# A change to a kernel

A Trainium2 kernel in raw Bass. Each change is traced through the code before it is run; then its result is given, and at the end why.

## The inputs

From the reference program:

~~~python
D_MODEL = 1024
BATCH = 1
SEQ = 512
DEPTH = 2
HEAD_DIM = 64
GROUP_HEADS = 4
GROUP_WIDTH = GROUP_HEADS * HEAD_DIM
N_GROUPS = 4
MIX_WIDTH = N_GROUPS * GROUP_WIDTH
BLOCK = 128
NEG_INF = -1e30
FOX_H = GROUP_HEADS
FOX_BIAS_INIT = 3.0
MLA_H = GROUP_HEADS
MLA_Q_RANK = D_MODEL // 4
MLA_KV_RANK = D_MODEL // 8
MLA_NOPE = HEAD_DIM
MLA_ROPE = HEAD_DIM // 2
MLA_V = HEAD_DIM
ROPE_THETA = 10000.0
SB_H = GROUP_HEADS
SWA_H = GROUP_HEADS
SWA_KV_H = 2
WINDOW = 128
D_FF = ((8 * D_MODEL + 767) // 768) * 256
ALPHA = (2.0 * DEPTH) ** 0.25
BETA = (8.0 * DEPTH) ** -0.25
SPLIT_SIZES = (
    FOX_H * HEAD_DIM, FOX_H * HEAD_DIM, FOX_H * HEAD_DIM, FOX_H,
    MLA_Q_RANK, MLA_KV_RANK, MLA_ROPE,
    SB_H * HEAD_DIM, SB_H * HEAD_DIM, SB_H * HEAD_DIM,
    SWA_H * HEAD_DIM, SWA_KV_H * HEAD_DIM, SWA_KV_H * HEAD_DIM,
)
IN_WIDTH = sum(SPLIT_SIZES)
MIX_WIDTH_2 = D_MODEL
DA_WIDTH = MIX_WIDTH_2 // 2
SC_WIDTH = MIX_WIDTH_2 // 4
DA_HEAD_DIM = 64
Q_BLOCK = 128
def setup_inputs(seed=0):
    out = dict(first_inputs(seed))
    for name, value in second_inputs(seed + 1).items():
        if name != "x":
            out[name + "_2"] = value
    return out
def setup_inputs(seed=0):
    import zlib
    import numpy as np
    out = dict(_drawn_inputs(seed))
    spreads = {}
    factors = {'fox_b_f': 26.392,
     'mla_g_q': 8.0,
     'mla_g_kv': 4.183,
     'swa_sinks': 3.68,
     'mix_g': 2.832,
     'ffn1_norm_2': 4.28,
     'lam_k1_2': 5.857,
     'lam_k2_2': 8.0,
     'subln_gain_2': 20.45,
     'lru_conv_b_2': 13.626,
     'lru_ba_2': 170.939,
     'lru_bx_2': 64.0,
     'ffn2_norm_2': 6.345,
     'final_norm_2': 21.102,
     'mix_norm_2': 3.077,
     'lru_wa_2': 3.109}
    for name, (base, spread) in spreads.items():
        noise = np.random.default_rng([zlib.crc32(name.encode()), seed]).standard_normal(out[name].shape)
        drawn = base * np.exp(spread * noise) if base else spread * noise
        out[name] = __import__('jax').numpy.asarray(drawn.astype(out[name].dtype))
    for name, factor in factors.items():
        out[name] = (out[name] * factor).astype(out[name].dtype)
    return out
~~~

## The kernel

This version passes the check below. Parts that the changes do not touch are left out, as marked.

~~~python
from contextlib import ExitStack, contextmanager
import math
import numpy as np
import concourse.bass as bass
from concourse import mybir
F32 = mybir.dt.float32
F32R = mybir.dt.float32r
ALU = mybir.AluOpType
ACT = mybir.ActivationFunctionType
AX = mybir.AxisListType
P = 128
D = 1024
S = 512
DEPTH = 2
HD = 64
DC = D // P
TT = S // P
FF = 2816
FC = FF // P
NEG = -1e30
ALPHA = (2.0 * DEPTH) ** 0.25
ROPE = 32
BUCKETS = 32
SLOTS = 4
# ... lines 25 to 33 left out
C2 = dict(ffn1=0, mix=8, ffn2=16, sc_w=24, lru_w=30, lru_b=38, ba=40, bx=42, lam=44, subln=46,
          final=47, lq1=55, lk1=56, lq2=57, lk2=58)
N2 = 59
# ... lines 37 to 42 stand in the diff
        self.found = {}
        self.loops = []
# ... lines 45 to 57 left out
        self.total, self.base, self.open, self.events = credit, [], [[]], {}
# ... lines 59 to 65 left out
        for key in mine:
# ... lines 67 to 70 left out
    def done(self, key, n=1):
        assert key not in self.events, (self.name, key)
        self.total += n
        self.events[key] = [self.total, {}]
        self.open[-1].append(key)
        self.counts.found[self.name] = self.events
        return self.sem, n
    def number(self, key, rounds=None):
# ... lines 79 to 86 left out
    def after(self, key, rounds=None):
        return self.sem, self.number(key, rounds)
    def before(self, key):
        return self.sem, self.number(key) - self.credit
    def carried(self, first, again):
        known = self.counts.known
        if not known:
            return self.sem, 1
        (start, _), (later, loops) = known[self.name][first], known[self.name][again]
        name, _, i = self.counts.loops[-1]
        each = loops[name][0]
        assert later == start + each, (self.name, first, again)
        return self.sem, start + i * each
    def slot(self, key, depth):
        if not self.counts.known:
            return 0
        value, loops = self.counts.known[self.name][key]
        assert all(each % depth == 0 for each, _ in loops.values()), (self.name, key, loops)
        return (value - self.credit - 1) % depth
def build(nc, t, known):
    counts = Counts(known)
    loop = counts.loop
    with ExitStack() as ctx:
        def sb(name, shape, dt=F32):
            return ctx.enter_context(nc.sbuf_tensor(name, shape, dt))
        def overlay(*entries):
            with ExitStack() as scope:
                return [scope.enter_context(nc.sbuf_tensor(*entry)) for entry in entries]
# ... lines 115 to 119 left out
        resid = sb("resid", [P, DC, S])
# ... lines 121 to 127 left out
        ones = sb("ones", [P, P])
        zero = sb("zero", [P, 1])
        par1 = sb("par1", [P, N1])
        par2 = sb("par2", [P, N2 + 2])
        small = sb("small", [P, 128])
# ... lines 133 to 144 stand in the diff
         lat_hi, lat_lo) = overlay(
            ("qmix", [P, DC, S], F32), ("fox_k", [P, 2, S], F32), ("fox_v", [P, TT, 256], F32),
            ("sb_k", [P, 2, S], F32), ("sw_v", [P, TT, 384], F32), ("swa_k", [P, S], F32),
# ... lines 148 to 167 left out
        bank_s = [ctx.enter_context(nc.psum_tensor(f"bank_s{i}", [P, S], F32)) for i in range(4)]
        stat_bank = bank_s[3]
# ... lines 170 to 175 left out
        x_in = [signal(f"x_in{c}") for c in range(DC)]
# ... lines 177 to 183 left out
        w_used = signal("w_used", SLOTS)
        sums = signal("sums")
# ... lines 186 to 189 left out
        x_hi = signal("x_hi")
        squared = signal("squared")
        rooted = signal("rooted")
        affine = signal("affine")
        gated = signal("gated")
        act_step = signal("act_step")
        v_read = signal("v_read", 2)
        x_lo = signal("x_lo")
        value = signal("value")
        centered = signal("centered")
        scaled = signal("scaled")
# ... lines 201 to 203 left out
        added = signal("added")
        product = signal("product")
        dve_step = signal("dve_step")
# ... lines 207 to 229 left out
                    pool.wait_ge(w_used.sem, w_split.before(("unit", u))[1])
# ... lines 231 to 236 left out
        def _(pe):
# ... lines 238 to 240 left out
            def v_bank(key):
                pe.wait_ge(*v_read.before(key))
                return bank_v[v_read.slot(key, 2)]
# ... lines 244 to 246 left out
            def unit(key):
                pe.wait_ge(w_split.sem, w_used.number(key))
                return w_used.slot(key, SLOTS)
            def mm3(out, lhs_hi, lhs_lo, rhs_hi, rhs_lo, first, last):
                pe.matmul(out, lhs_hi, rhs_hi, start=first, stop=False)
                pe.matmul(out, lhs_hi, rhs_lo, start=False, stop=False)
                return pe.matmul(out, lhs_lo, rhs_hi, start=False, stop=last)
            def w_tile(u, k, n=P):
                return w_hi[:, u, k * n:(k + 1) * n], w_lo[:, u, k * n:(k + 1) * n]
            def project(key, bank, wait=None, hi=xn_hi, lo=xn_lo):
                u = unit(key)
                b = bank(key)
                for c in range(DC):
                    if wait:
                        pe.wait_ge(*wait(c))
                    mm = mm3(b[:, :], *w_tile(u, c), hi[:, c, :], lo[:, c, :], c == 0, c == DC - 1)
                mm.then_inc(*w_used.done(key))
            def is_split(tag):
                return lambda c: x_lo.after((tag, c))
# ... lines 266 to 279 left out
            def token_sums(key, source, n=0, bank=stat_bank):
                for tile in range(TT):
                    mm = pe.matmul(bank[:, n + tile:n + tile + 1], source[:, tile * P:(tile + 1) * P],
                                   ones[:, 0:1], start=True, stop=True, skip_group_check=True)
                mm.then_inc(*sums.done(key))
            def spread(tag, groups=1):
                for g in range(groups):
                    pe.wait_ge(*diag_ready.after((tag, g)))
                    pe.matmul(bank_s[g][:, :], ones[:, :], diag[:, g * TT:(g + 1) * TT, :], start=True, stop=True
                              ).then_inc(*sums.done((tag, "spread", g)))
            def square_sums(tag, wait=None):
                pe.wait_ge(*(wait or added.after((tag, DC - 1))))
                token_sums((tag, "sum"), work[:, 2, :])
# ... lines 293 to 334 stand in the diff
                b = a_bank(key)
                for j in range(n):
                    mm = pe.transpose(b[:, j * P:(j + 1) * P], source[:, j * P:(j + 1) * P], ident[:, :])
                mm.then_inc(*turned.done(key))
            def attend(items, scores, turn_item, finish, extra=None):
                lag = 3
# ... lines 341 to 442 left out
            for m in range(8):
                b = (v_bank if m % 2 else a_bank)(("t5", m))
                rows = slice(0, BUCKETS + 1)
                pe.matmul(b[:, 0:T5W], rel_hi[rows, m, :], bucket_r[rows, :], start=True, stop=False)
# ... lines 447 to 463 stand in the diff
                    project(("sq", n), a_bank)
                for n in range(2):
                    project(("sk", n), v_bank)
                for n in range(2):
                    project(("wq", n), a_bank)
                banks = [a_bank(("sv", 0)), v_bank(("sv", 1)), a_bank(("sv", 2)), v_bank(("sv", 3))]
                first = w_used.slot(("sv", "unit", 0), SLOTS)
                assert first + 3 <= SLOTS
                rows_hi, rows_lo = (w[:, first:first + 3, :].rearrange("p s c -> p (s c)") for w in (w_hi, w_lo))
                for n, chunks in enumerate(((0, 1), (2, 3, 4), (5, 6, 7))):
                    pe.wait_ge(w_split.sem, w_used.number(("sv", "unit", 0)) + n)
                    for tile in range(TT):
                        cut = slice(tile * P, (tile + 1) * P)
# ... lines 477 to 505 left out
                for n, tiles in enumerate(UV_TILES):
                    b = a_bank(("uv", n))
                    for k, tile in enumerate(tiles):
                        cut = slice(tile * P, (tile + 1) * P)
                        mm = mm3(b[:, k * 256:(k + 1) * 256], lat_hi[:, 2, cut], lat_lo[:, 2, cut],
                                 w_hi[:, u, 256:512], w_lo[:, u, 256:512], True, True)
                    mm.then_inc(*(sums.done(("uv", n)) if n < 2 else w_used.done("ukv")))
                fox()
                mla()
                stick()
# ... lines 516 to 528 stand in the diff
                project(("lg", 0), a_bank, is_split("rms2"))
                square_sums("rms2")
                project(("lg", 1), a_bank)
# ... lines 532 to 572 left out
        def _(act):
            def a_bank(key):
# ... lines 575 to 580 stand in the diff
                act.wait_ge(*dve_step.after((tag, "var")))
                act.activation(small[:, 16:16 + groups * TT], small[:, 0:groups * TT], ACT.Sqrt
                               ).then_inc(*rooted.done(tag))
            def copy_bank(key, ready, out, rows=slice(0, P), n=S, func=ACT.Copy, **kw):
                act.wait_ge(*ready.after(key))
# ... lines 586 to 601 left out
            def gained(tag, column, ready):
                for c in range(DC):
                    ready(c)
                    act.activation(xn_hi[:, c, :], resid[:, c, :], ACT.Copy, scale=par2[:, column + c:column + c + 1]
                                   ).then_inc(*x_hi.done((tag, c)))
# ... lines 607 to 627 stand in the diff
                    act.activation(work[:, k, :], a_bank((tag, gate, k))[:, :], ACT.Silu
                                   ).then_inc(*a_read.done((tag, gate, k)))
                    act.wait_ge(*v_read.after((tag, up, k)))
                    act.activation(h_hi[:, at, :], work[:, 2 + k:3 + k, :], ACT.Copy
                                   ).then_inc(*x_hi.done((tag, h, k)))
# ... lines 633 to 685 left out
            for m in range(0, 8, 2):
                copy_bank(("t5", m), sums, t5_row[:, m, :], n=T5W)
# ... lines 688 to 696 stand in the diff
            act.activation(strict_r[:, :], work[:, 0, P:2 * P], ACT.Copy).then_inc(*act_step.done("strict_r"))
            act.dma_start(par2[:, :], t["par2"][0]).then_inc(*par2_in.done("first", 16))
            with loop(act, "layer1", DEPTH) as l:
# ... lines 700 to 763 left out
                act.wait_ge(*a_read.after("stick"))
                early_squares("swa", 4, qmix[:, 6:8, :])
# ... lines 766 to 776 stand in the diff
                gained("rms2", C2["mix"], lambda c: act.wait_ge(*v_read.after(("ffn1", "down", c))))
                root("rms2", 1)
# ... lines 779 to 846 left out
        def _(dve):
            def v_bank(key):
                return bank_v[v_read.slot(key, 2)]
            def step(ins, key):
                ins.then_inc(*dve_step.done(key))
                dve.wait_ge(*dve_step.after(key))
            def split_lo(tag, c, source, hi=xn_hi, lo=xn_lo):
# ... lines 854 to 859 stand in the diff
                        j = g * TT + tile
                        ins = dve.tensor_scalar(diag[:, j, :], ident[:, :], small[:, column + j:column + j + 1],
                                                None, ALU.mult)
                    ins.then_inc(*diag_ready.done((tag, g)))
            def inverse_root(tag, groups, n, eps, source=stat_bank):
                dve.tensor_scalar(small[:, 0:groups * TT], source[:, 0:groups * TT], 1.0 / n, eps,
                                  ALU.mult, ALU.add).then_inc(*dve_step.done((tag, "var")))
                inverse(tag, groups)
            def add_pair(key, a, b):
                dve.tensor_tensor(a, a, b, ALU.add).then_inc(*added.done(key))
# ... lines 870 to 887 left out
            def accumulate(tag, c, out, chunk, ready=None):
                if c:
                    if ready:
                        dve.wait_ge(*ready)
                    if c > 1:
                        dve.wait_ge(*added.after((tag, c - 1)))
                    dve.tensor_tensor(out, chunk(0) if c == 1 else out, chunk(c), ALU.add).then_inc(*added.done((tag, c)))
# ... lines 895 to 901 left out
            def gained_lo(tag, column, c):
                dve.wait_ge(*x_hi.after((tag, c)))
                dve.scalar_tensor_tensor(out=xn_lo[:, c, :], in0=resid[:, c, :], scalar=par2[:, column + c:column + c + 1],
                                         in1=xn_hi[:, c, :].bitcast(F32), op0=ALU.mult, op1=ALU.subtract
                                         ).then_inc(*x_lo.done((tag, c)))
                sum_squares(tag, c)
            def times_factor(out, signalled, ready, source=None):
                dve.wait_ge(*ready)
# ... lines 910 to 938 stand in the diff
                    dve.wait_ge(*w_used.after((tag, up, k)))
                    dve.tensor_tensor(work[:, 2 + k, :], work[:, k, :], v_bank((tag, up, k))[:, :], ALU.mult
                                      ).then_inc(*v_read.done((tag, up, k)))
                    hidden_lo(tag, k, at, h)
                for k in range(2):
                    hidden(k, slice(k, k + 1), "gate0", "up0", "h0")
                with loop(dve, tag, FC // 2 - 1) as i:
                    for k in range(2):
                        hidden(k, bass.ds(i * 2 + (2 + k), 1), "gate", "up", "h")
# ... lines 948 to 951 left out
            def ffn_scaled(tag, stats):
# ... lines 953 to 962 left out
                for k in range(2):
                    hidden(k, slice(k, k + 1), "gate0", "up0", "h0")
# ... lines 965 to 985 stand in the diff
            heads = [(h, i) for h in range(4) for i in range(TT)]
# ... lines 987 to 1027 left out
            step(dve.tensor_copy(rel_hi[rows, :, :], rel_rows[rows, :, :]), "rel_hi")
            dve.tensor_tensor(rel_lo[rows, :, :], rel_rows[rows, :, :], rel_hi[rows, :, :].bitcast(F32), ALU.subtract
# ... lines 1030 to 1038 stand in the diff
                dve.wait_ge(*w_used.after("kr"))
                b = v_bank("kr")
# ... lines 1041 to 1082 left out
                for r, part in ((0, 2), (64, 3)):
                    dve.tensor_scalar(aug_k[r:r + 4, :], cum[0:4, :], 0.0, 1.0, ALU.mult, ALU.add)
                    dve.tensor_scalar(aug_k[r + 32:r + 36, :], work[0:4, part, :], -1.0, None, ALU.mult)
                    ins = dve.tensor_copy(aug_q[r + 32:r + 36, :, :], one_hot)
                ins.then_inc(*dve_step.done("aug"))
                for n in range(2):
                    keep(("sk", n), w_used, sb_k[:, n, :])
                for tile in (1, 3):
# ... lines 1091 to 1098 stand in the diff
                    b = v_bank(key)
                    dve.tensor_scalar(mla_q[0:HD, h, :], b[0:HD, :], 96.0 ** -0.5, None, ALU.mult
# ... lines 1101 to 1105 left out
                for h in range(4):
                    r = slice(h * ROPE, (h + 1) * ROPE)
                    ins = dve.tensor_tensor(work[64:96, h, :], b[r, :], rope[r, 1, :], ALU.mult)
# ... lines 1109 to 1133 left out
                        "stick")
                early_add("swa")
# ... lines 1136 to 1157 stand in the diff
                ins.then_inc(*dve_step.done("lam_products"))
                factor("rms2")
# ... lines 1160 to 1267 left out
                for c in range(DC):
                    dve.wait_ge(*w_used.after(("wout", c)))
                    dve.tensor_tensor(resid[:, c, :], resid[:, c, :], v_bank(("wout", c))[:, :], ALU.add
                                      ).then_inc(*v_read.done(("wout", c)))
# ... lines 1272 to 1278 stand in the diff
                                         in1=scale_by[:, :], op0=ALU.mult, op1=ALU.mult).then_inc(*scaled.done(("final", c)))
    return counts.found
def _cols_unit(w):
    return w.reshape(DC, P, P).transpose(1, 0, 2).reshape(P, UNIT)
def _proj_units(w):
    return [_cols_unit(w[:, c:c + P]) for c in range(0, w.shape[1], P)]
# ... lines 1285 to 1296 left out
def _units(a):
    half_of = (np.arange(ROPE) + ROPE // 2) % ROPE
    pairs = [0, 2, 1, 3]
    out = []
    for l in range(DEPTH):
        w = a["w_in"][l]
        cut = dict(zip("fq fk fv fg cq ckv kr sq sk sv wq wk wv".split(), np.split(
            w, np.cumsum([256, 256, 256, 4, 256, 128, 32, 256, 256, 256, 256, 128]), axis=1)))
        first = np.zeros((D, P), np.float32)
        first[:, 0:4] = cut["fg"]
        first[:, 32:64] = cut["kr"][:, half_of]
# ... lines 1308 to 1316 stand in the diff
        out += list(rows.reshape(P, 3, UNIT).transpose(1, 0, 2)) + _proj_units(cut["wk"])
        uq = a["mla_w_uq"][l]
# ... lines 1319 to 1323 left out
        wo = a["w_o"][l].copy()
# ... lines 1325 to 1337 left out
    pairs = [0, 2, 1, 3]
    par1 = np.zeros((DEPTH, P, N1), np.float32)
# ... lines 1340 to 1354 left out
        for name, source in (("ffn1", "ffn1_norm_2"), ("mix", "mix_norm_2"), ("ffn2", "ffn2_norm_2"),
                             ("lru_b", "lru_conv_b_2"), ("lam", "lru_lambda_2"), ("subln", "subln_gain_2")):
# ... lines 1357 to 1382 left out
    scale = f32(96.0 ** -0.5)
# ... lines 1384 to 1394 left out
    return dict(ident=np.eye(P, dtype=f32), mask=causal, strict=strict,
                bucket_of=bucket_of, rope=np.ascontiguousarray(rope), alibi=np.ascontiguousarray(alibi))
def arrays(inputs):
    a = {k: np.asarray(v) for k, v in inputs.items()}
    par1, par2, lru_w = _parameters(a)
    return dict(_tables(), w_stream=_units(a), par1=par1, par2=par2, lru_w=lru_w,
                x=np.ascontiguousarray(a["x"][0].T.reshape(DC, P, S).transpose(1, 0, 2)),
                rel=a["rel_bias_2"], rel_far=np.tile(a["rel_bias_2"][BUCKETS - 1:], (BUCKETS, 1)))
def program(nc, ins):
    t = {name: nc.dram_tensor(f"in_{name}", a.shape, F32, kind="ExternalInput").ap() for name, a in ins.items()}
    t["out"] = nc.dram_tensor("out_0", (P, DC, S), F32, kind="ExternalOutput").ap()
    rows = nc.dram_tensor("t5_rows", (8, P, T5W), F32, kind="Internal")
# ... lines 1407 to 1412 left out
    ins = arrays(inputs)
# ... lines 1414 to 1422 left out
~~~

## The check

Each version is built for the chip and then run in the instruction-level simulator with its race detector on. The run must end, and the outputs must be finite and agree with the reference within bounds. A version can fail by a data race, a semaphore race, a deadlock, NaN or inf, wrong values, a read of memory that it has not written, or a refusal by the build. The simulator fills memory that was never written with NaN and refuses most reads of bytes that still belong to an earlier tile.

## Change 1, to the kernel above

~~~diff
--- before.py
+++ after.py
@@ -37,6 +37,16 @@
 UV_TILES = ((0, 1), (2,), (3,))
 GROUPS = ("fox", "mla", "stick", "swa")
 T5W = 3 * P
+HALVES = (slice(0, S // 2), slice(S // 2, S))
+LN_HALVED = dict(ln1=DC - 2, ln2=DC - 1)
+LN_SOURCE = dict(ln1=("wo",), ln2=("ffn", "down"))
+def ln_parts(tag):
+    first = LN_HALVED[tag]
+    return [(c, None) for c in range(first)] + [(c, s) for s in range(2) for c in range(first, DC)]
+def ln_key(tag, c, s, *name):
+    return (*(name or LN_SOURCE[tag]), c) + (() if c < LN_HALVED[tag] else (s,))
+def ln_cut(s):
+    return slice(0, S) if s is None else HALVES[s]
 class Counts:
     def __init__(self, known):
         self.known = known or {}
@@ -133,12 +143,14 @@
         cum = sb("cum", [4, S])
         scale_by, diag = overlay(("scale_by", [P, S], F32), ("diag", [P, 4 * TT, P], F32))
         aug_k, aug_q = overlay(("aug_k", [P, S], F32R), ("aug_q", [P, 4, S], F32R))
+        ln_shift, ln_sum, ln_squares, ln_square = overlay(
+            ("ln_shift", [P, S], F32), ("ln_sum", [P, S], F32), ("ln_squares", [P, S], F32),
+            ("ln_square", [P, 2, S], F32))
         sb("place_of_factors", [P, 5 * S])
         work = sb("work", [P, 4, S])
         xn_hi, xn_lo = overlay(("xn_hi", [P, DC, S], F32R), ("xn_lo", [P, DC, S], F32R))
         probs_t, probs = overlay(("probs_t", [P, 2, TT, S], F32), ("probs", [P, 4, S], F32))
         probs2_t, probs2 = overlay(("probs2_t", [P, 2, TT, S], F32), ("probs2", [P, 8, S], F32))
-        squares, = overlay(("squares", [P, DC, S], F32))
         sb("place_of_xn", [P, 2 * DC * S])
         h_hi, h_lo = overlay(("h_hi", [P, FC, S], F32R), ("h_lo", [P, FC, S], F32R))
         (qmix, fox_k, fox_v, sb_k, sw_v, swa_k, cq, mla_q, mla_k, mla_v, rope, alibi,
@@ -293,42 +305,93 @@
             def early_sums(tag, ready, source):
                 pe.wait_ge(*ready)
                 token_sums((tag, "sum"), source, 0, a_bank(tag))
-            def mean(tag):
-                pe.wait_ge(*added.after((tag, DC - 1)))
+            def ln_shift_sum(tag):
+                pe.wait_ge(*added.after((tag, "first")))
                 pe.matmul(bank_s[0][:, :], ones[:, :], work[:, 3, :], start=True, stop=True
-                          ).then_inc(*sums.done((tag, "mean")))
-            def variance(tag):
-                for c in range(0, DC, 2):
-                    pe.wait_ge(*added.after((tag, "pair", c)))
-                    token_sums((tag, "pair", c), squares[:, c, :], c // 2 * TT)
-                spread(tag)
-            def down(tag):
+                          ).then_inc(*sums.done((tag, "shift")))
+            def ln_stats(tag, s):
+                cut = HALVES[s]
+                b = bank_s[1 + s]
+                pe.wait_ge(*added.after(ln_key(tag, DC - 2, s, tag, "sum")))
+                pe.matmul(b[:, HALVES[0]], ones[:, :], ln_sum[:, cut], start=True, stop=False)
+                pe.wait_ge(*v_read.after(ln_key(tag, DC - 1, s)))
+                pe.matmul(b[:, HALVES[0]], ones[:, :], resid[:, DC - 1, cut], start=False, stop=True)
+                pe.wait_ge(*added.after(ln_key(tag, DC - 2, s, tag, "squares")))
+                pe.matmul(b[:, HALVES[1]], ones[:, :], ln_squares[:, cut], start=True, stop=False)
+                pe.wait_ge(*squared.after(ln_key(tag, DC - 1, s, tag)))
+                pe.matmul(b[:, HALVES[1]], ones[:, :], ln_square[:, (DC - 1) % 2, cut], start=False, stop=True
+                          ).then_inc(*sums.done((tag, "stats", s)))
+            def project_out(tag):
+                for c in range(DC - 2):
+                    project(("wo", c), v_bank, is_split("mixnorm") if c == 0 else None)
+                    if c == 2:
+                        ln_shift_sum(tag)
+                used = [unit(("wo", c)) for c in (DC - 2, DC - 1)]
+                for s, cut in enumerate(HALVES):
+                    for c, u in zip((DC - 2, DC - 1), used):
+                        b = v_bank(("wo", c, s))
+                        for k in range(DC):
+                            mm = mm3(b[:, cut], *w_tile(u, k), xn_hi[:, k, cut], xn_lo[:, k, cut], k == 0, k == DC - 1)
+                        mm.then_inc(*(w_used.done(("wo", c)) if s else sums.done(("wo", c, s))))
+                        if s == 1 and c == DC - 2:
+                            ln_stats(tag, 0)
+            def project_halves(pairs, wait, lag, between=None):
+                units, banks = {}, {}
+                for s, cut in enumerate(HALVES):
+                    for n in range(DC + lag):
+                        for p, pair in enumerate(pairs):
+                            c = n - p * lag
+                            if not 0 <= c < DC:
+                                continue
+                            if p == 0:
+                                pe.wait_ge(*wait(c, s))
+                            for key, bank in pair:
+                                if key not in units:
+                                    units[key], banks[key] = unit(key), bank(key)
+                                mm = mm3(banks[key][:, cut], *w_tile(units[key], c), xn_hi[:, c, cut], xn_lo[:, c, cut],
+                                         c == 0, c == DC - 1)
+                                if s == 1 and c == DC - 1:
+                                    mm.then_inc(*w_used.done(key))
+                        if between and s == 0 and n == lag:
+                            between()
+            def down(tag, norm=None):
                 for c in range(DC):
-                    key = (tag, "down", c)
-                    b = v_bank(key)
-                    for f in range(FC):
-                        i = c * FC + f
-                        if i % 8 == 0:
-                            u = unit((tag, "wd", i // 8))
-                        if c == 0:
-                            pe.wait_ge(*(x_lo.after((tag, "h", f % 2), f // 2 - 1) if f > 1 else x_lo.after((tag, "h0", f))))
-                        mm = mm3(b[:, :], *w_tile(u, i % 8), h_hi[:, f, :], h_lo[:, f, :], f == 0, f == FC - 1)
-                        if i % 8 == 7:
-                            mm.then_inc(*w_used.done((tag, "wd", i // 8)))
-                        elif f == FC - 1:
-                            mm.then_inc(*sums.done(key))
-            def ffn(tag, split, stats=None):
-                for k in range(2):
-                    project((tag, "gate0", k), a_bank, None if k else split)
-                    if stats and k == 0:
-                        square_sums(*stats)
-                    project((tag, "up0", k), v_bank)
-                    if stats and k == 0:
-                        spread(stats[0])
+                    halves = HALVES if norm and c == DC - 1 else (slice(0, S),)
+                    for s, cut in enumerate(halves):
+                        key = (tag, "down", c, s) if len(halves) > 1 else (tag, "down", c)
+                        b = v_bank(key)
+                        for f in range(FC):
+                            i = c * FC + f
+                            if i % 8 == 0 and s == 0:
+                                unit((tag, "wd", i // 8))
+                            u = w_used.slot((tag, "wd", i // 8), SLOTS)
+                            if c == 0:
+                                pe.wait_ge(*(x_lo.after((tag, "h", f % 2), f // 2 - 1) if f > 1 else x_lo.after((tag, "h0", f))))
+                            mm = mm3(b[:, cut], *w_tile(u, i % 8), h_hi[:, f, cut], h_lo[:, f, cut], f == 0, f == FC - 1)
+                            if i % 8 == 7 and s == len(halves) - 1:
+                                mm.then_inc(*w_used.done((tag, "wd", i // 8)))
+                            elif f == FC - 1:
+                                mm.then_inc(*sums.done(key))
+                            if s == 1 and f == 8:
+                                ln_stats(norm, 0)
+                    if norm and c == 2:
+                        ln_shift_sum(norm)
+                if norm:
+                    ln_stats(norm, 1)
+            def ffn_rest(tag):
                 with loop(pe, tag, FC // 2 - 1):
                     for k in range(2):
                         project((tag, "gate", k), a_bank)
                         project((tag, "up", k), v_bank)
+            def ffn(tag, split, stats):
+                for k in range(2):
+                    project((tag, "gate0", k), a_bank, None if k else split)
+                    if k == 0:
+                        square_sums(*stats)
+                    project((tag, "up0", k), v_bank)
+                    if k == 0:
+                        spread(stats[0])
+                ffn_rest(tag)
                 down(tag)
             def turn(key, source, n):
                 pe.wait_ge(*probs_ready.after(key))
@@ -447,17 +510,16 @@
                 pe.matmul(b[:, 0:T5W], rel_lo[rows, m, :], bucket_r[rows, :], start=False, stop=True
                           ).then_inc(*sums.done(("t5", m)))
             with loop(pe, "layer1", DEPTH):
-                project("kr", v_bank, lambda c: x_lo.carried(("in1", c), ("ln2", c)))
-                for n in range(3):
-                    project(("c", n), a_bank)
+                project_halves(((("kr", v_bank), (("c", 0), a_bank)), ((("c", 1), a_bank), (("fk", 0), v_bank))),
+                               lambda c, s: x_lo.carried(("in1", c, s), ("ln2", c, s)), 4)
+                project(("c", 2), a_bank)
                 for n in range(2):
                     project(("fq", n), a_bank)
                 pe.wait_ge(*added.after(("lat", "pair")))
                 token_sums(("lat", "sum", 0), mla_q[:, 0, :])
                 pe.wait_ge(*squared.after(("lat", 2)))
                 token_sums(("lat", "sum", 2), mla_q[:, 2, :], TT)
-                for n in range(2):
-                    project(("fk", n), v_bank)
+                project(("fk", 1), v_bank)
                 spread("lat", 2)
                 project_rows("fv", 2, 256)
                 for n in range(2):
@@ -516,13 +578,11 @@
                 swa()
                 early_sums("swa", added.after(("swa", "squares")), cq[:, 0, :])
                 spread("mixnorm", 4)
-                for c in range(DC):
-                    project(("wo", c), v_bank, is_split("mixnorm") if c == 0 else None)
-                mean("ln1")
-                variance("ln1")
-                ffn("ffn", is_split("ln1"))
-                mean("ln2")
-                variance("ln2")
+                project_out("ln1")
+                project_halves([[(("ffn", "gate0", k), a_bank), (("ffn", "up0", k), v_bank)] for k in range(2)],
+                               lambda c, s: x_lo.after(("ln1", c, s)), 4, lambda: ln_stats("ln1", 1))
+                ffn_rest("ffn")
+                down("ffn", "ln2")
             with loop(pe, "layer2", DEPTH):
                 ffn("ffn1", lambda c: x_lo.carried(("first", c), ("next", c)),
                     ("rms1", added.carried(("first", DC - 1), ("next", DC - 1))))
@@ -575,6 +635,8 @@
                 return bank_a[a_read.slot(key, 2)]
             def split_hi(tag, c, source, dest=xn_hi):
                 act.activation(dest[:, c, :], source, ACT.Copy).then_inc(*x_hi.done((tag, c)))
+            def split_hi_half(tag, c, s, source):
+                act.activation(xn_hi[:, c, HALVES[s]], source, ACT.Copy).then_inc(*x_hi.done((tag, c, s)))
             def square(key, source, out):
                 act.activation(out, source, ACT.Square).then_inc(*squared.done(key))
             def root(tag, groups):
@@ -607,21 +669,36 @@
                     if c >= 2:
                         act.wait_ge(*added.after((tag, max(c - 2, 1))))
                     square((tag, c), resid[:, c, :], work[:, c % 2, :])
-            def norm_ln(tag, columns, split):
-                for c in range(DC):
-                    act.wait_ge(*centered.after((tag, c)))
-                    square((tag, c), resid[:, c, :], squares[:, c, :])
-                root(tag, 1)
+            def norm_ln(tag, columns):
                 g, b = (C1[x] for x in columns)
-                for c in range(DC + 1):
-                    if c < DC:
-                        act.wait_ge(*scaled.after((tag, c)))
-                        act.activation(resid[:, c, :], resid[:, c, :], ACT.Identity, scale=par1[:, g + c:g + c + 1],
-                                       bias=par1[:, b + c:b + c + 1]).then_inc(*affine.done((tag, c)))
-                    if c and split:
-                        act.wait_ge(*affine.after((tag, c - 1)))
-                        split_hi(tag, c - 1, resid[:, c - 1, :])
-                act.wait_ge(*affine.after((tag, DC - 1)))
+                def square_of(c, s):
+                    act.wait_ge(*(centered.after((tag, c)) if c < 2 else v_read.after(ln_key(tag, c, s))))
+                    if c > 1:
+                        act.wait_ge(*added.after(ln_key(tag, max(c - 2, 1), s, tag, "squares")))
+                    square(ln_key(tag, c, s, tag), resid[:, c, ln_cut(s)], ln_square[:, c % 2, ln_cut(s)])
+                def factors(s):
+                    var = work[:, 3, HALVES[s]]
+                    act.wait_ge(*sums.after((tag, "stats", s)))
+                    act.activation(var, bank_s[1 + s][:, HALVES[0]], ACT.Square, scale=1.0 / D
+                                   ).then_inc(*act_step.done((tag, "mean2", s)))
+                    act.wait_ge(*dve_step.after((tag, "var", s)))
+                    act.activation(var, var, ACT.Sqrt).then_inc(*rooted.done((tag, s)))
+                def apply(s):
+                    cut = HALVES[s]
+                    factors(s)
+                    for c in range(DC):
+                        gain, bias = par1[:, g + c:g + c + 1], par1[:, b + c:b + c + 1]
+                        act.wait_ge(*scaled.after((tag, c, s)))
+                        act.activation(xn_hi[:, c, cut], resid[:, c, cut], ACT.Identity, scale=gain, bias=bias
+                                       ).then_inc(*x_hi.done((tag, c, s)))
+                        act.activation(resid[:, c, cut], resid[:, c, cut], ACT.Identity, scale=gain, bias=bias
+                                       ).then_inc(*affine.done((tag, c, s)))
+                        if s == 0 and c == 1:
+                            square_of(DC - 1, 1)
+                for c, s in ln_parts(tag)[:-1]:
+                    square_of(c, s)
+                apply(0)
+                apply(1)
             def ffn(tag):
                 def hidden(k, at, gate, up, h):
                     act.wait_ge(*w_used.after((tag, gate, k)))
@@ -688,9 +765,10 @@
             act.wait_ge(*a_read.after(("t5", 6)))
             act.wait_ge(*v_read.after(("t5", 7)))
             act.dma_start(t5_dram.rearrange("m q w -> q m w"), t5_row[:, :, :]).then_inc(*t5_out.done("rows", 16))
-            for c in range(DC):
-                act.wait_ge(*x_in[c].after("x"))
-                split_hi("in1", c, resid[:, c, :])
+            for s in range(2):
+                for c in range(DC):
+                    act.wait_ge(*x_in[c].after("x"))
+                    split_hi_half("in1", c, s, resid[:, c, HALVES[s]])
             act.wait_ge(*const_in.after("strict"))
             act.activation(ident_r[:, :], ident[:, :], ACT.Copy).then_inc(*act_step.done("ident_r"))
             act.activation(mask_r[:, :], work[:, 0, 0:P], ACT.Copy).then_inc(*act_step.done("mask_r"))
@@ -766,11 +844,11 @@
                 keep_sums("swa", 3)
                 root("mixnorm", 4)
                 apply_norm("mixnorm", 4, 2, xn_hi)
-                norm_ln("ln1", ("ln1_g", "ln1_b"), True)
+                norm_ln("ln1", ("ln1_g", "ln1_b"))
                 ffn("ffn")
-                norm_ln("ln2", ("ln2_g", "ln2_b"), True)
+                norm_ln("ln2", ("ln2_g", "ln2_b"))
             act.wait_ge(*par2_in.after("first"))
-            act.wait_ge(*x_lo.after(("ln2", DC - 1)))
+            act.wait_ge(*x_lo.after(("ln2", DC - 1, 1)))
             gained("first", C2["ffn1"], lambda c: None)
             with loop(act, "layer2", DEPTH) as l:
                 ffn_scaled("ffn1", "rms1")
@@ -854,6 +932,10 @@
                 dve.wait_ge(*x_hi.after((tag, c)))
                 dve.tensor_tensor(lo[:, c, :], source, hi[:, c, :].bitcast(F32), ALU.subtract
                                   ).then_inc(*x_lo.done((tag, c)))
+            def split_lo_half(tag, c, s):
+                dve.wait_ge(*x_hi.after((tag, c, s)))
+                dve.tensor_tensor(xn_lo[:, c, HALVES[s]], resid[:, c, HALVES[s]], xn_hi[:, c, HALVES[s]].bitcast(F32),
+                                  ALU.subtract).then_inc(*x_lo.done((tag, c, s)))
             def diagonals(tag, groups, column):
                 for g in range(groups):
                     for tile in range(TT):
@@ -910,29 +992,92 @@
                 dve.tensor_tensor(out, out if source is None else source, scale_by[:, :], ALU.mult).then_inc(*signalled)
             def col(par, table, name, c=0):
                 return par[:, table[name] + c:table[name] + c + 1]
-            def sum_chunks(tag, c, ready):
-                accumulate(tag, c, work[:, 3, :], lambda c: resid[:, c, :], ready)
-            def norm_ln(tag, split):
-                dve.wait_ge(*sums.after((tag, "mean")))
-                for c in range(DC + 2):
-                    if c < DC:
-                        dve.scalar_tensor_tensor(out=resid[:, c, :], in0=bank_s[0][:, :], scalar=-1.0 / D,
-                                                 in1=resid[:, c, :], op0=ALU.mult, op1=ALU.add
-                                                 ).then_inc(*centered.done((tag, c)))
-                    if c >= 2 and c % 2:
-                        dve.wait_ge(*squared.after((tag, c - 2)))
-                        add_pair((tag, "pair", c - 3), squares[:, c - 3, :], squares[:, c - 2, :])
-                dve.wait_ge(*sums.after((tag, "pair", DC - 2)))
-                step(dve.tensor_reduce(small[:, 16:16 + TT], stat_bank[:, 0:4 * TT].rearrange("p (g t) -> p t g", t=TT),
-                                       AX.X, ALU.add), (tag, "sum"))
-                inverse_root(tag, 1, D, 1e-5, small[:, 16:16 + TT])
-                dve.wait_ge(*sums.after((tag, "spread", 0)))
-                for c in range(DC + 2):
-                    if c < DC:
-                        dve.tensor_tensor(resid[:, c, :], resid[:, c, :], bank_s[0][:, :], ALU.mult
-                                          ).then_inc(*scaled.done((tag, c)))
-                    if c >= 2 and split:
-                        split_lo(tag, c - 2, resid[:, c - 2, :])
+            def norm_ln(tag, ready):
+                rstd, offset, mean, var = (work[:, n, :] for n in range(4))
+                def out_bank(c, s):
+                    return v_bank(ln_key(tag, c, s))
+                def base(c):
+                    dve.scalar_tensor_tensor(out=resid[:, c, :], in0=resid[:, c, :], scalar=ALPHA, in1=ln_shift[:, :],
+                                             op0=ALU.mult, op1=ALU.add).then_inc(*dve_step.done((tag, "base", c)))
+                def evict(c, s):
+                    cut = ln_cut(s)
+                    dve.wait_ge(*ready(c, s))
+                    dve.wait_ge(*dve_step.after((tag, "base", c)))
+                    dve.tensor_tensor(resid[:, c, cut], resid[:, c, cut], out_bank(c, s)[:, cut], ALU.add
+                                      ).then_inc(*v_read.done(ln_key(tag, c, s)))
+                def add_sum(c, s):
+                    cut = ln_cut(s)
+                    dve.wait_ge(*v_read.after(ln_key(tag, c, s)))
+                    if c > 3:
+                        dve.wait_ge(*added.after(ln_key(tag, c - 1, s, tag, "sum")))
+                    dve.tensor_tensor(ln_sum[:, cut], (resid[:, 2, :] if c == 3 else ln_sum[:, :])[:, cut],
+                                      resid[:, c, cut], ALU.add).then_inc(*added.done(ln_key(tag, c, s, tag, "sum")))
+                def add_square(c, s):
+                    cut = ln_cut(s)
+                    dve.wait_ge(*squared.after(ln_key(tag, c, s, tag)))
+                    if c > 1:
+                        dve.wait_ge(*added.after(ln_key(tag, c - 1, s, tag, "squares")))
+                    dve.tensor_tensor(ln_squares[:, cut], (ln_square[:, 0, :] if c == 1 else ln_squares[:, :])[:, cut],
+                                      ln_square[:, c % 2, cut], ALU.add
+                                      ).then_inc(*added.done(ln_key(tag, c, s, tag, "squares")))
+                def factors(s):
+                    cut, b = HALVES[s], bank_s[1 + s]
+                    dve.wait_ge(*sums.after((tag, "stats", s)))
+                    step(dve.tensor_scalar(mean[:, cut], b[:, HALVES[0]], 1.0 / D, None, ALU.mult), (tag, "mean", s))
+                    step(dve.tensor_scalar(rstd[:, cut], b[:, HALVES[1]], 1.0 / D, 1e-5, ALU.mult, ALU.add),
+                         (tag, "square", s))
+                    dve.wait_ge(*act_step.after((tag, "mean2", s)))
+                    dve.tensor_tensor(var[:, cut], rstd[:, cut], var[:, cut], ALU.subtract).then_inc(*dve_step.done((tag, "var", s)))
+                    dve.wait_ge(*rooted.after((tag, s)))
+                    step(dve.reciprocal(rstd[:, cut], var[:, cut]), (tag, "rstd", s))
+                    step(dve.scalar_tensor_tensor(out=offset[:, cut], in0=mean[:, cut], scalar=-1.0, in1=rstd[:, cut],
+                                                  op0=ALU.mult, op1=ALU.mult), (tag, "offset", s))
+                def apply(s, after_two=None):
+                    cut = HALVES[s]
+                    for n in range(DC + 3):
+                        if n < DC:
+                            dve.tensor_tensor(resid[:, n, cut], resid[:, n, cut], rstd[:, cut], ALU.mult
+                                              ).then_inc(*dve_step.done((tag, "times", n, s)))
+                        if 1 <= n <= DC:
+                            dve.wait_ge(*dve_step.after((tag, "times", n - 1, s)))
+                            dve.tensor_tensor(resid[:, n - 1, cut], resid[:, n - 1, cut], offset[:, cut], ALU.add
+                                              ).then_inc(*scaled.done((tag, n - 1, s)))
+                        if n >= 3:
+                            dve.wait_ge(*affine.after((tag, n - 3, s)))
+                            split_lo_half(tag, n - 3, s)
+                        if n == 1 and after_two:
+                            after_two()
+                for c in range(2):
+                    dve.wait_ge(*ready(c, None))
+                    dve.scalar_tensor_tensor(out=resid[:, c, :], in0=resid[:, c, :], scalar=ALPHA, in1=out_bank(c, None)[:, :],
+                                             op0=ALU.mult, op1=ALU.add).then_inc(*v_read.done(ln_key(tag, c, None)))
+                dve.wait_ge(*v_read.after(ln_key(tag, 1, None)))
+                dve.tensor_tensor(work[:, 3, :], resid[:, 0, :], resid[:, 1, :], ALU.add).then_inc(*added.done((tag, "first")))
+                dve.wait_ge(*sums.after((tag, "shift")))
+                step(dve.tensor_scalar(ln_shift[:, :], bank_s[0][:, :], -1.0 / (2 * P), None, ALU.mult), (tag, "shift"))
+                for c in range(2):
+                    dve.tensor_tensor(resid[:, c, :], resid[:, c, :], ln_shift[:, :], ALU.add).then_inc(*centered.done((tag, c)))
+                base(2)
+                late = LN_HALVED[tag] < DC - 1
+                for c, s in ln_parts(tag)[2:-1]:
+                    evict(c, s)
+                    if s != 1 and c < DC - 1:
+                        base(c + 1)
+                    if 3 <= c < DC - 1:
+                        add_sum(c, s)
+                    if s is None or c == DC - 2:
+                        if s != 1:
+                            add_square(c - 1, None)
+                    if c == (DC - 1 if late else DC - 2):
+                        add_square(DC - 2, s)
+                factors(0)
+                def last_part():
+                    evict(DC - 1, 1)
+                    if late:
+                        add_square(DC - 2, 1)
+                apply(0, last_part)
+                factors(1)
+                apply(1)
             def ffn(tag):
                 def hidden(k, at, gate, up, h):
                     dve.wait_ge(*a_read.after((tag, gate, k)))
@@ -965,21 +1110,16 @@
                 with loop(dve, tag, FC // 2 - 1) as i:
                     for k in range(2):
                         hidden(k, bass.ds(i * 2 + (2 + k), 1), "gate", "up", "h")
-            def down(tag, first, second, swap, after_chunk=None):
+            def down_ready(tag, c):
+                end = c * FC + FC - 1
+                return w_used.after((tag, "wd", end // 8)) if end % 8 == 7 else sums.after((tag, "down", c))
+            def down(tag, after_chunk):
                 for c in range(DC):
                     key = (tag, "down", c)
-                    end = c * FC + FC - 1
-                    dve.wait_ge(*(w_used.after((tag, "wd", end // 8)) if end % 8 == 7 else sums.after(key)))
-                    b = v_bank(key)
-                    if swap:
-                        ins = dve.scalar_tensor_tensor(out=resid[:, c, :], in0=b[:, :], scalar=second,
-                                                       in1=resid[:, c, :], op0=ALU.mult, op1=ALU.add)
-                    else:
-                        ins = dve.scalar_tensor_tensor(out=resid[:, c, :], in0=resid[:, c, :], scalar=first,
-                                                       in1=b[:, :], op0=ALU.mult, op1=ALU.add)
-                    ins.then_inc(*v_read.done(key))
-                    if after_chunk:
-                        after_chunk(c)
+                    dve.wait_ge(*down_ready(tag, c))
+                    dve.scalar_tensor_tensor(out=resid[:, c, :], in0=v_bank(key)[:, :], scalar=0.5,
+                                             in1=resid[:, c, :], op0=ALU.mult, op1=ALU.add).then_inc(*v_read.done(key))
+                    after_chunk(c)
             def keep(key, ready, out, rows=slice(0, P), n=S):
                 dve.wait_ge(*ready.after(key))
                 dve.tensor_copy(out, v_bank(key)[rows, 0:n]).then_inc(*v_read.done(key))
@@ -1030,9 +1170,10 @@
                               ).then_inc(*dve_step.done("rel_lo"))
             for m in range(1, 8, 2):
                 keep(("t5", m), sums, t5_row[:, m, :], n=T5W)
-            for c in range(DC):
-                dve.wait_ge(*x_in[c].after("x"))
-                split_lo("in1", c, resid[:, c, :])
+            for s in range(2):
+                for c in range(DC):
+                    dve.wait_ge(*x_in[c].after("x"))
+                    split_lo_half("in1", c, s)
             dve.wait_ge(*act_step.after("strict_r"))
             with loop(dve, "layer1", DEPTH):
                 dve.wait_ge(*par_in.after("tables1"))
@@ -1091,8 +1232,6 @@
                     dve.wait_ge(*(sums.after(("sv", 1)) if tile == 1 else w_used.after(("sv", "units"))))
                     dve.tensor_copy(sw_v[:, tile, :], v_bank(("sv", tile))[:, 0:384]).then_inc(*v_read.done(("sv", tile)))
                 keep("wk", w_used, swa_k[:, :])
-                dve.wait_ge(*v_read.after("wk"))
-                dve.sem_inc(*v_read.done("skipped"))
                 for h in range(4):
                     key = ("uq", h)
                     dve.wait_ge(*sums.after(key))
@@ -1136,22 +1275,15 @@
                 dve.wait_ge(*a_read.after("swa"))
                 inverse_root("mixnorm", 4, 256, 1e-6, small)
                 apply_norm("mixnorm", 4, 2, lambda c: qmix[:, c, :], lambda c: col(par1, C1, "mix_g", c), xn_hi, xn_lo)
-                for c in range(DC):
-                    dve.wait_ge(*w_used.after(("wo", c)))
-                    dve.scalar_tensor_tensor(out=resid[:, c, :], in0=resid[:, c, :], scalar=ALPHA,
-                                             in1=v_bank(("wo", c))[:, :], op0=ALU.mult, op1=ALU.add
-                                             ).then_inc(*v_read.done(("wo", c)))
-                    sum_chunks("ln1", c, v_read.after(("wo", c)))
-                norm_ln("ln1", True)
+                norm_ln("ln1", lambda c, s: sums.after(("wo", c, s)) if s == 0 else w_used.after(("wo", c)))
                 ffn("ffn")
-                down("ffn", ALPHA, 1.0, False, lambda c: sum_chunks("ln2", c, v_read.after(("ffn", "down", c))))
-                norm_ln("ln2", True)
+                norm_ln("ln2", lambda c, s: sums.after(("ffn", "down", c, s)) if s == 0 else down_ready("ffn", c))
             dve.wait_ge(*par2_in.after("first"))
             for c in range(DC):
                 gained_lo("first", C2["ffn1"], c)
             with loop(dve, "layer2", DEPTH):
                 ffn_scaled("ffn1", "rms1")
-                down("ffn1", 1.0, 0.5, True, lambda c: gained_lo("rms2", C2["mix"], c))
+                down("ffn1", lambda c: gained_lo("rms2", C2["mix"], c))
                 for m, (q, k) in enumerate((("lq1", "lk1"), ("lq2", "lk2"))):
                     ins = dve.tensor_tensor(small[0:HD, 64 + m:65 + m], par2[0:HD, C2[q]:C2[q] + 1],
                                             par2[0:HD, C2[k]:C2[k] + 1], ALU.mult)
@@ -1272,7 +1404,7 @@
                     gained_lo("rms3", C2["ffn2"], c)
                 ffn_scaled("ffn2", "rms3")
                 dve.wait_ge(*par2_in.after("next"))
-                down("ffn2", 1.0, 0.5, True, lambda c: gained_lo("next", C2["ffn1"], c))
+                down("ffn2", lambda c: gained_lo("next", C2["ffn1"], c))
             factor("final")
             for c in range(DC):
                 dve.scalar_tensor_tensor(out=resid[:, c, :], in0=resid[:, c, :], scalar=col(par2, C2, "final", c),
@@ -1308,9 +1440,8 @@
         first[:, 64:96] = cut["kr"]
         wq = cut["wq"].reshape(D, 4, HD)[:, pairs].reshape(D, 256)
         out.append(_cols_unit(first))
-        out += _proj_units(np.concatenate([cut["cq"], cut["ckv"]], 1))
-        for name in ("fq", "fk"):
-            out += _proj_units(cut[name])
+        c, fk = _proj_units(np.concatenate([cut["cq"], cut["ckv"]], 1)), _proj_units(cut["fk"])
+        out += [c[0], c[1], fk[0], c[2]] + _proj_units(cut["fq"]) + [fk[1]]
         out += _row_units(cut["fv"])
         out += _proj_units(cut["sq"]) + _proj_units(cut["sk"]) + _proj_units(wq)
         rows = np.concatenate([cut["sv"], cut["wv"]], 1).reshape(DC, P, 384).transpose(1, 0, 2)
~~~

### Trace

1. The diff, hunk by hunk.
 - Helpers: `LN_HALVED`, `ln_parts`, `ln_key`, `ln_cut`. ln1 halves chunks 6 and 7; ln2 halves chunk 7.
 - SBUF: `ln_shift, ln_sum, ln_squares, ln_square` in `place_of_factors`; `squares` removed.
 - PE: `ln_shift_sum` (bank_s[0]), `ln_stats` (bank_s[1+s]), `project_out`, `project_halves`, a new `down`; the start of layer 1 is reordered.
 - ACT: halved splits and a new `norm_ln` that writes `xn_hi` and `resid`.
 - DVE: a new `norm_ln`, `down_ready`, a simpler `down`, halved splits; the `"skipped"` increment is removed.
 - Host: `_units` order.

2. Space. The new overlay is S+S+S+2S = 5S, exactly `sb("place_of_factors", [P, 5 * S])`. It aliases scale_by (S), diag (16·128 = 4S) and the aug pair (S+4S). `ln_shift` is written only after PE's shift matmul. That matmul follows all the mixnorm waits and DVE's own mixnorm work, so earlier diag reads are past. The next layer's aug writes follow `("stats", 1)`, whose last matmul is PE's final read of `ln_square`. No live aliasing appears in the printed lines.

3. Weight stream. Does consumption still match the unit order? In `project_halves`, done is called at s=1, c=7: kr and c0 at n=7, c1 and fk0 at n=11. Then come c2, fq0, fq1, fk1. The host emits `first`, `c[0], c[1], fk[0], c[2]`, fq, `fk[1]`. They agree; four units fill four slots. Eight units still precede fv, so `assert first + 3 <= SLOTS` sees the same position.

4. Slot parity of v_read. Is an even total lost with `"skipped"` gone? wo grows from 8 to 10, the FFN down from 8 to 9, and skipped falls from 1 to 0: a net +2, even. The assertion `each % depth == 0` holds if it held before. DVE evicts wo as (6,0), (7,0), (6,1), (7,1), the order in which PE asks for `v_bank`, so each bank is reused only after its read.

5. `carried`. in1 marks 16 x_lo events, s outer and c inner. The last 16 events of layer 1 are ln2 in that order, from `apply(0)` then `apply(1)`. Thus later = start + each, which meets `assert later == start + each`.

6. `down` with halves. Chunk 7 covers i = 154 to 175, units 19, 20 and 21. In s=0, unit() waits at i=160 and 168, and no unit is released because `s == len(halves) - 1` is false. At i=175 the elif signals `sums.done((ffn,down,7,0))`. s=1 releases units at 159, 167 and 175. DVE's `down_ready("ffn", 7)` has end 175, 175 % 8 = 7, so it takes w_used. Three units stay resident in four slots.

7. The arithmetic. `ln_sum` starts at chunk 2 plus chunk 3; are chunks 0 and 1 missing? `ln_shift` is minus the mean of their 256 values, added to every chunk, so chunks 0 and 1 sum to zero. PE adds chunk 7 from `resid`. Squares start with chunks 0 and 1, run to 6, and PE adds 7. Then rstd holds E[x²]+1e-5, ACT's Square with scale 1/D gives mean², and the result is x·rstd − mean·rstd. The values are right.

8. ln1 loop by hand. Parts from 2: 2..5, (6,0), (7,0), (6,1).
 - c=2: evict, base(3), add_square(1).
 - c=5: evict, base(6), add_sum(5), add_square(4).
 - (6,0): evict, base(7), add_sum(6,0), add_square(5).
 - (7,0): evict, add_square(6,0).
 - (6,1): evict, add_sum(6,1).
 - last_part: evict(7,1), add_square(6,1).

 ln2, with late false: at c=6 add_square(5) and add_square(6) both run, then (7,0) evicts only. Every event named in `ln_stats` is produced.

9. Double buffer `ln_square[:, c % 2]`. ACT's square 2 waits for added squares 1, which consumed both slots; square (7,s) waits for squares 5. PE reads slot 1 after `squared` 7. DVE's running sums wait for the previous `added` event, so same-engine read-after-write is guarded.

10. Deadlock. Does ACT's `square_of(DC - 1, 1)` cross DVE's last_part? DVE at n=1 emits scaled(0), then last_part, which needs squared(6,1), queued by ACT before `apply(0)`. Then n=2 emits scaled(1), on which ACT's c=1 waits; ACT next waits for v_read(7,1), already signalled. PE's stats 1 sits at n=4 of the s=0 pass and needs x_lo(4,0), which depends on stats 0 and on DVE's last_part, not on stats 1. wo (7,1) precedes it. In ln2 stats 1 follows the whole of `down`. No cycle.

11. xn overwritten early? ACT `apply(0)` writes half 0 after stats 0, which PE issues after both half-0 wo chunks. Half 1 waits for stats 1, after (7,1). The remaining half-1 reads touch other bytes. `resid` half 0 is scaled only after stats 0, past PE's resid read and the half-0 squares.

12. Accumulation groups. `ln_stats` closes the sum group (stop=True) before starting squares in the same bank. The Trainium skill's PSUM page says `first_mm` clears bits over the bank, not data, so the finished half survives. In `project_halves` the half-0 group of each bank closes before half 1 starts, and the four keys occupy two a and two v banks.

13. Work rows. PE has read `work[:, 3]` before ACT writes mean² there: sums shift leads to centered, for which ACT waited. `step` guards mean, rstd and offset. The FFN's Silu overwrites rows 0 and 1 only after ACT waited for scaled(7,1), past DVE's last reads of rstd and offset.

14. Concurrent PSUM reads. ACT's `act.activation(var, bank_s[1 + s][:, HALVES[0]], ACT.Square` and DVE's `mean` and `rstd` reads wait on the same `sums.after((tag, "stats", s))`; nothing separates them. The Trainium skill's PSUM page reports that ScalarE and VectorE reads of one bank and quadrant collide on the chip. Nothing writes the bank then, so there is no read-write or write-write race. Whether this check's detector counts two reads as a conflict is not shown; this point stays open.

15. Removed waits. The final `affine` wait of ACT's `norm_ln` is gone. ACT's later `gained("first")` reads `resid` after `x_lo.after(("ln2", DC - 1, 1))`, which follows DVE's wait for affine(7,1). Closed.

16. Weighing. Counts, orders, values and waits close. The riskiest new access is the pair of reads in step 14; as data it is closed by the shared `sums` wait, as a bank conflict only if reads alone do not count. A pass is the likelier forecast, with a bank conflict as the main alternative.

Verdict before the run: it passes the check (chance of passing: 73 in 100).

### Result

The version failed with a data race.

~~~text
PsumBankConflict: PSUM bank conflict (core 0): Activation READ(bank_s1) and the earlier DVE READ(bank_s1) both use PSUM bank 5, partitions 0-31, and nothing orders them: the earlier instruction is DVE instruction #351 and engine Activation is only synchronized with DVE instructions through #349.
Prior Instruction I-10330 : DVE TensorScalarPtr wait:S[sums]>=R[DVE_tmp_10327] out=[dt.float32@work_set+1024:[[2048, 128], [1, 256]]] in=[dt.float32@bank_s1_set:[[512, 128], [1, 256]], 0.0009765625] op0=AluOpType.mult reverse0=False op1=AluOpType.bypass reverse1=False apply_transpose=False is_tensor_scalar_addr=False is_scalar_tensor_tensor=False is_tensor_tensor_scan=False negate_second_output=False  update:S[dve_step]++1
Current Instruction I-8027 : ACT Activation wait:S[sums]>=R[Activation_tmp_8024] out=[dt.float32@work_set+1536:[[2048, 128], [1, 256]]] in=[dt.float32@bank_s1_set:[[512, 128], [1, 256]], 0, 0.0009765625, 0] func=ActivationFunctionType.Square  update:S[act_step]++1
~~~

## Trying a fix

Step 14 found this fault. The current instruction is ACT's Square reading `bank_s1` into `work_set+1536`; the earlier one is DVE #351, the `mean` read into `work_set+1024`. ACT knows DVE only through #349. ACT must wait until `(tag, "square", s)`, DVE's last bank read, completes.

~~~diff
--- before.py
+++ after.py
@@ -680,4 +680,5 @@
                     var = work[:, 3, HALVES[s]]
                     act.wait_ge(*sums.after((tag, "stats", s)))
+                    act.wait_ge(*dve_step.after((tag, "square", s)))
                     act.activation(var, bank_s[1 + s][:, HALVES[0]], ACT.Square, scale=1.0 / D
                                    ).then_inc(*act_step.done((tag, "mean2", s)))
~~~

The added wait puts ACT's read after both DVE reads of the bank, for both halves and both norms. DVE signals `square` before it waits for `mean2`, so no cycle arises, and its next increment, `var`, follows `mean2`, so the count stays exact. No semaphore count or space total changes. The remaining risk is a second fault hidden behind this early stop, in the reordered layer start or the left-out lines. Chance of passing: 84 in 100.

The patched version failed with a data race.

~~~text
RaceCondition: Single-core race (core 0)
WRITE(par1) without proper synchronization with prior op READ(par1) which is Activation instruction #373, but this WRITE is only synchronized with Activation instructions through #371. The current op is SDMA packets on HWDGE queue of Activation (qActDynamicHW) engines 0,1,2,3,4,5,6,7,8,9,10,11,12,13,14,15 (#15 on engine 0).
Prior Instruction I-8342 : ACT Activation out=[dt.float32@resid_set+2816:[[4096, 128], [1, 256]]] in=[dt.float32@resid_set+2816:[[4096, 128], [1, 256]], dt.float32@par1_set+37:[[48, 128], [1, 1]], dt.float32@par1_set+29:[[48, 128], [1, 1]], 0] func=ActivationFunctionType.Identity  update:S[affine]++1
[cut]
~~~

### A second try, on top of the first

The bank conflict is gone; this is another fault that it hid. A DMA on ACT's queue overwrites `par1`, and nothing orders it after ACT #373's read. Offset 2816 = 5·512 + 256, so #373 is the `affine` of chunk 5, half 1. ACT issues two instructions per chunk, so #371 is chunk 4's. The last thing ACT waits for in `norm_ln` is `scaled` of chunk 7; DVE emits it after `split_lo_half` of chunk 4, which waited for that chunk's `affine`. Hence "through #371". The change deleted `act.wait_ge(*affine.after((tag, DC - 1)))`; step 15 justified this by `gained("first")` alone. The DMA's line is left out, likely at the next layer's start; the message is cut. ACT must again wait for its last `affine`, now `(tag, DC - 1, 1)`. Placed in `norm_ln`, the wait covers both norms, as before.

~~~diff
--- before.py
+++ after.py
@@ -701,4 +701,5 @@
                 apply(0)
                 apply(1)
+                act.wait_ge(*affine.after((tag, DC - 1, 1)))
             def ffn(tag):
                 def hidden(k, at, gate, up, h):
~~~

The restored wait sits after `apply(1)`, where the last `affine` is the newest increment of that semaphore, and only ACT makes it. Every ACT read of `par1` in the norm then precedes the DMA. ACT has already issued the awaited instruction, so no deadlock can follow, and no count or space total changes. The risk left is another unseen consumer of an order the change removed, in the next layer's left-out lines or in layer 2. Chance of passing: 82 in 100.

The patched version passed the check.

The runs confirm that both waits together pass, for both norms; the patched version was not run on a chip. The second wait was tested on top of the first. Both races are cured by order. ACT's mean square can no longer overlap either of DVE's reads of the bank, into `mean` and into `rstd`, and ACT's own `sums` wait is now implied by DVE's. The restored wait also follows ln1, where no printed line shows a write to `par1`. That the DMA stands at the next layer's start was a guess.

## Why change 1 failed

On the Trainium skill's PSUM page, two engines may not use one bank and quadrant at once, even for reads. The shared `sums` event orders both readers after PE, not against each other. Before the change only DVE read the norm's banks; ACT's root read `small`. On a chip the reads would be harmed where they overlap: `PSUM_COLLISION`, status 1004, mostly wrong data (not run).

The second rule: a DMA that overwrites bytes that an engine's instructions read must be issued after the last such read of them has completed. The DMA engines run apart from ACT, so issuing the DMA from ACT's queue does not hold it behind ACT's earlier reads. Before the change the wait for chunk `DC - 1` at the end of ACT's `norm_ln` gave that order for the layer parameters.

The trace in hindsight. Step 14 found the pair, quoting ACT's read and naming DVE's, then left it open: "Whether this check's detector counts two reads as a conflict is not shown". Step 16 then forecast a pass although nothing showed that reads do not count. The PSUM page, cited in step 14, reports ScalarE-read with VectorE-read raising the error on 20/20 executes, and the result shows that the detector reports such a pair.

Step 15 noticed the removed `affine` wait but asked only who reads `resid` afterwards, and wrote "Closed". ACT's `affine` activations also read `par1` for gain and bias, and `scaled` of the last chunk implies only the `affine` of chunk 4. Who overwrites `par1` stands in left-out lines, so the printed code showed the missing order but not the DMA.

Among the recounts that hold are those of steps 3, 4, 6 and 8.

To carry over. When a change lets ScalarE and VectorE both read a PSUM bank after the same semaphore event, look for a wait between the two reads; per the PSUM page, reads of one bank and quadrant by both engines at once collide even at disjoint columns. When a change removes an engine's wait for its own last instruction, list every operand of the instructions that it covered, and ask what may overwrite each.
